# Pacing of the sample-token generator beside the prompt projections in the mixer

A Trainium2 kernel in Tile, reviewed for correctness before it was run.

## The reference

~~~python
import jax, jax.numpy as jnp
from jax import lax
import numpy as np
D_MODEL = 1024
BATCH = 1
SEQ = 512
DEPTH = 2
DEC_BATCH = 8
DEC_SEQ = 8
PAST_LEN = 4096
PAGE_SIZE = 128
D_RNN = D_MODEL
N_RNN_BLOCKS = 16
RNN_BLOCK = D_RNN // N_RNN_BLOCKS
CONV_A_WIDTH = 4
C_LRU = 8.0
D_SC = D_MODEL
CONV_B_WIDTH = 3
PROJ_COLS = D_RNN + 3 * D_SC + 2 * D_MODEL
N_KEYS = 128
N_EXPERTS = N_KEYS * N_KEYS
PEER_HEADS = 8
D_KEY = 256
D_KEY_HALF = D_KEY // 2
TOPK = 16
PEER_BLOCK = 128
EPS = 1e-6
kernel_name = "hybrid_rglru_shortconv_peer_step"
def rmsnorm(x, g):
    xf = x.astype(jnp.float32)
    var = jnp.mean(xf * xf, axis=-1, keepdims=True)
    return (xf * lax.rsqrt(var + EPS)).astype(x.dtype) * g
def modulate(h, shift, scale):
    return h * (1.0 + scale[:, None, :]) + shift[:, None, :]
def causal_depthwise_conv(x, buf, w, b):
    width = w.shape[0]
    t = x.shape[1]
    xp = jnp.concatenate([buf.astype(x.dtype), x], axis=1)
    y = xp[:, 0:t] * w[0]
    for k in range(1, width):
        y = y + xp[:, k:k + t] * w[k]
    if b is not None:
        y = y + b
    return y, xp[:, -(width - 1):]
def block_diag_linear(x, w, b):
    bsz, t, c = x.shape
    xb = x.reshape(bsz, t, N_RNN_BLOCKS, RNN_BLOCK)
    y = jnp.einsum('btnj,njk->btnk', xb, w.astype(jnp.float32))
    return y.reshape(bsz, t, c) + b.astype(jnp.float32)
def rglru(xc, h0, is_prompt, w_a, b_a, w_x, b_x, lam):
    xf = xc.astype(jnp.float32)
    r = jax.nn.sigmoid(block_diag_linear(xf, w_a, b_a))
    i = jax.nn.sigmoid(block_diag_linear(xf, w_x, b_x))
    log_a = -C_LRU * r * jax.nn.softplus(-lam.astype(jnp.float32))
    a = jnp.exp(log_a)
    mult = jnp.sqrt(-jnp.expm1(2.0 * log_a))
    t = xc.shape[1]
    if is_prompt:
        first = (jnp.arange(t) == 0)[None, :, None]
        mult = jnp.where(first, 1.0, mult)
    bterm = mult * (i * xf)
    def combine(left, right):
        a1, b1 = left
        a2, b2 = right
        return a1 * a2, a2 * b1 + b2
    a_cum, b_cum = lax.associative_scan(combine, (a, bterm), axis=1)
    h = a_cum * h0.astype(jnp.float32)[:, None, :] + b_cum
    return h.astype(xc.dtype), h[:, -1].astype(xc.dtype)
def peer(h, w_q, sub_keys, u_tab, v_tab):
    bsz, t, d = h.shape
    hf = h.reshape(-1, d)
    n = hf.shape[0]
    pad = (-n) % PEER_BLOCK
    hp = jnp.pad(hf, ((0, pad), (0, 0))).reshape(-1, PEER_BLOCK, d)
    def block(xb):
        tb = xb.shape[0]
        q = (xb @ w_q).reshape(tb, PEER_HEADS, 2, D_KEY_HALF)
        s = jnp.einsum('thpd,hpkd->thpk', q, sub_keys).astype(jnp.float32)
        sv, si = lax.top_k(s, TOPK)
        cand = sv[:, :, 0, :, None] + sv[:, :, 1, None, :]
        cand_idx = si[:, :, 0, :, None] * N_KEYS + si[:, :, 1, None, :]
        cand = cand.reshape(tb, PEER_HEADS, TOPK * TOPK)
        cand_idx = cand_idx.reshape(tb, PEER_HEADS, TOPK * TOPK)
        fv, fi = lax.top_k(cand, TOPK)
        idx = jnp.take_along_axis(cand_idx, fi, axis=-1)
        g = jax.nn.softmax(fv, axis=-1)
        ue = u_tab[idx]
        act = jax.nn.gelu(jnp.einsum('thkd,td->thk', ue, xb).astype(jnp.float32), approximate=False)
        ve = v_tab[idx]
        return jnp.einsum('thk,thkd->td', (g * act).astype(xb.dtype), ve)
    out = lax.map(block, hp)
    return out.reshape(-1, d)[:n].reshape(bsz, t, d)
def trunk_layer(x, c, buf_a, h0, buf_b, is_prompt, w_ada, b_ada, norm1, norm2, w_in,
                conv_a_w, conv_a_b, rg_w_a, rg_b_a, rg_w_x, rg_b_x, rg_lambda,
                conv_b_w, w_out, peer_w_q, peer_sub_keys, peer_u, peer_v):
    mod = c @ w_ada + b_ada
    sh1, sc1, g1, sh2, sc2, g2 = jnp.split(mod, 6, axis=-1)
    hn = modulate(rmsnorm(x, norm1), sh1, sc1)
    proj = hn @ w_in
    xa = proj[..., :D_RNN]
    o = D_RNN
    bg = proj[..., o:o + D_SC]
    cg = proj[..., o + D_SC:o + 2 * D_SC]
    xs = proj[..., o + 2 * D_SC:o + 3 * D_SC]
    o = o + 3 * D_SC
    ga = proj[..., o:o + D_MODEL]
    gb = proj[..., o + D_MODEL:o + 2 * D_MODEL]
    xa_c, new_buf_a = causal_depthwise_conv(xa, buf_a, conv_a_w, conv_a_b)
    ya, h_last = rglru(xa_c, h0, is_prompt, rg_w_a, rg_b_a, rg_w_x, rg_b_x, rg_lambda)
    u = cg * xs
    uc, new_buf_b = causal_depthwise_conv(u, buf_b, conv_b_w, None)
    yb = bg * uc
    merged = jax.nn.sigmoid(ga) * ya + jax.nn.sigmoid(gb) * yb
    x = x + g1[:, None, :] * (merged @ w_out)
    hn2 = modulate(rmsnorm(x, norm2), sh2, sc2)
    x = x + g2[:, None, :] * peer(hn2, peer_w_q, peer_sub_keys, peer_u, peer_v)
    return x, new_buf_a, h_last, new_buf_b
def setup_inputs(seed: int = 0) -> dict:
    key = jax.random.key(seed)
    ks = jax.random.split(key, 32)
    D = D_MODEL
    f32 = jnp.float32
    def nrm(k, shape, s):
        return jax.random.normal(k, shape, f32) * s
    a0 = jax.random.uniform(ks[18], (DEPTH, D_RNN), f32, 0.9, 0.999)
    a_base = a0 ** (1.0 / C_LRU)
    rg_lambda = jnp.log(a_base) - jnp.log1p(-a_base)
    return {
        'x_prompt': nrm(ks[0], (BATCH, SEQ, D), 1.0),
        'x_sample': nrm(ks[1], (DEC_BATCH, DEC_SEQ, D), 1.0),
        'c_prompt': nrm(ks[2], (BATCH, D), 1.0),
        'c_sample': nrm(ks[3], (DEC_BATCH, D), 1.0),
        'state_conv_a': nrm(ks[4], (DEPTH, DEC_BATCH, CONV_A_WIDTH - 1, D_RNN), 1.0),
        'state_h': nrm(ks[5], (DEPTH, DEC_BATCH, D_RNN), 0.5),
        'state_conv_b': nrm(ks[6], (DEPTH, DEC_BATCH, CONV_B_WIDTH - 1, D_SC), 1.0),
        'w_ada': nrm(ks[7], (DEPTH, D, 6 * D), 0.5 * D ** -0.5),
        'b_ada': nrm(ks[8], (DEPTH, 6 * D), 0.02),
        'norm1': 1.0 + nrm(ks[9], (DEPTH, D), 0.02),
        'norm2': 1.0 + nrm(ks[10], (DEPTH, D), 0.02),
        'w_in': nrm(ks[11], (DEPTH, D, PROJ_COLS), D ** -0.5),
        'conv_a_w': nrm(ks[12], (DEPTH, CONV_A_WIDTH, D_RNN), CONV_A_WIDTH ** -0.5),
        'conv_a_b': nrm(ks[13], (DEPTH, D_RNN), 0.02),
        'rg_w_a': nrm(ks[14], (DEPTH, N_RNN_BLOCKS, RNN_BLOCK, RNN_BLOCK), RNN_BLOCK ** -0.5),
        'rg_b_a': nrm(ks[15], (DEPTH, D_RNN), 0.02),
        'rg_w_x': nrm(ks[16], (DEPTH, N_RNN_BLOCKS, RNN_BLOCK, RNN_BLOCK), RNN_BLOCK ** -0.5),
        'rg_b_x': nrm(ks[17], (DEPTH, D_RNN), 0.02),
        'rg_lambda': rg_lambda,
        'conv_b_w': nrm(ks[19], (DEPTH, CONV_B_WIDTH, D_SC), CONV_B_WIDTH ** -0.5),
        'w_out': nrm(ks[20], (DEPTH, D, D), D ** -0.5),
        'peer_w_q': nrm(ks[21], (DEPTH, D, PEER_HEADS * D_KEY), D ** -0.5),
        'peer_sub_keys': nrm(ks[22], (DEPTH, PEER_HEADS, 2, N_KEYS, D_KEY_HALF), D_KEY_HALF ** -0.5),
        'peer_u': nrm(ks[23], (DEPTH, N_EXPERTS, D), D ** -0.5),
        'peer_v': nrm(ks[24], (DEPTH, N_EXPERTS, D), 0.5 * PEER_HEADS ** -0.5),
        'final_norm': 1.0 + nrm(ks[25], (D,), 0.02),
    }
def reference(x_prompt, x_sample, c_prompt, c_sample, state_conv_a, state_h, state_conv_b,
              w_ada, b_ada, norm1, norm2, w_in, conv_a_w, conv_a_b, rg_w_a, rg_b_a,
              rg_w_x, rg_b_x, rg_lambda, conv_b_w, w_out, peer_w_q, peer_sub_keys,
              peer_u, peer_v, final_norm):
    xp = x_prompt
    xs = x_sample
    bp = x_prompt.shape[0]
    buf_a_p = jnp.zeros((bp, CONV_A_WIDTH - 1, D_RNN), x_prompt.dtype)
    buf_b_p = jnp.zeros((bp, CONV_B_WIDTH - 1, D_SC), x_prompt.dtype)
    h0_p = jnp.zeros((bp, D_RNN), x_prompt.dtype)
    ca_p, hh_p, cb_p, ca_s, hh_s, cb_s = [], [], [], [], [], []
    for l in range(DEPTH):
        w = (w_ada[l], b_ada[l], norm1[l], norm2[l], w_in[l], conv_a_w[l], conv_a_b[l],
             rg_w_a[l], rg_b_a[l], rg_w_x[l], rg_b_x[l], rg_lambda[l], conv_b_w[l],
             w_out[l], peer_w_q[l], peer_sub_keys[l], peer_u[l], peer_v[l])
        xp, na, nh, nb = trunk_layer(xp, c_prompt, buf_a_p, h0_p, buf_b_p, True, *w)
        ca_p.append(na)
        hh_p.append(nh)
        cb_p.append(nb)
        xs, na, nh, nb = trunk_layer(xs, c_sample, state_conv_a[l], state_h[l],
                                     state_conv_b[l], False, *w)
        ca_s.append(na)
        hh_s.append(nh)
        cb_s.append(nb)
    y_prompt = rmsnorm(xp, final_norm)
    y_sample = rmsnorm(xs, final_norm)
    return (y_prompt, y_sample, jnp.stack(ca_p, 0), jnp.stack(hh_p, 0), jnp.stack(cb_p, 0),
            jnp.stack(ca_s, 0), jnp.stack(hh_s, 0), jnp.stack(cb_s, 0))
_drawn_inputs = setup_inputs
def setup_inputs(seed=0):
    import zlib
    import numpy as np
    out = dict(_drawn_inputs(seed))
    spreads = {}
    factors = {'norm2': 5.873, 'rg_b_a': 8.0, 'rg_b_x': 6.534, 'final_norm': 2.788}
    for name, (base, spread) in spreads.items():
        noise = np.random.default_rng([zlib.crc32(name.encode()), seed]).standard_normal(out[name].shape)
        drawn = base * np.exp(spread * noise) if base else spread * noise
        out[name] = __import__('jax').numpy.asarray(drawn.astype(out[name].dtype))
    for name, factor in factors.items():
        out[name] = (out[name] * factor).astype(out[name].dtype)
    return out
~~~

## The kernel before

This version passed the check below.

Parts that the change does not touch are left out, as marked.

~~~python
import collections
from contextlib import ExitStack
import numpy as np
import concourse.bass as bass
import concourse.tile as tile
from concourse import mybir
from concourse.masks import make_identity
from concourse._compat import with_exitstack
F32 = mybir.dt.float32
F32R = mybir.dt.float32r
BF16 = mybir.dt.bfloat16
F16 = mybir.dt.float16
I32 = mybir.dt.int32
U32 = mybir.dt.uint32
AF = mybir.ActivationFunctionType
ALU = mybir.AluOpType
AX = mybir.AxisListType
P = 128
L = 2
D = 1024
KT = D // P
NP = 512
SB, ST = 8, 8
NS = SB * ST
T = NP + NS
HA = 256
PARTS = [(0, HA), (HA, NP)]
NSEQ = 1 + SB
NEXP = 16384
TD = 384
NT = TD // P
NG = (NP - TD) // 64
NA = 72
NS_ = NA - 16
GI = 8
NCH = TD // 16
EPS = 1e-6
NEG = -3.0e38
GS = 16384.0
LEN = [16 // (a + 1) for a in range(16)]
OFF = [sum(LEN[:a]) for a in range(16)]
NC = sum(LEN)
ROWSETS = [(0, 1), (1, 2), (2, 3), (3, 4), (4, 5), (5, 8), (8, 16)]
AHEAD = 2000
NOW = 0
TROW = 1
TIES = (14, 18, 22)
PACE = 0.8
NAT = 18
ONPE = (0, 256)
SQ = 4
X1, X2, X3 = 2, 3, 5
EARLY = 20000
BOTH = 5
UAHEAD = 1
RAWS, HIS = 3, 4
ROWS = 5
XTS = 3
WORK = 9
SIDE = (3.0, 3.5)
MPUMP, QRATE, ARATE, BPUMP = 2.5, 0.0, 0.4, (3.0, 1.3)
O_BADA, O_N1, O_N2, O_CAB, O_RBA, O_RBX, O_LAM, O_CAW, O_CBW, NV = 0, 48, 56, 64, 72, 80, 88, 96, 128, 152
@with_exitstack
def hybrid_step(ctx: ExitStack, tc: tile.TileContext, xT, cT, wada, vecs, fnorm, win, wout, wq, swin, swout, swq, subk,
                rgwa, rgwx, bufa, h0, bufb, uT, vP, utab, vtab, o_y, o_ca, o_h, o_cb):
    nc = tc.nc
    V, S, G, PE, SY = nc.vector, nc.scalar, nc.gpsimd, nc.tensor, nc.sync
    cp = ctx.enter_context(tc.tile_pool(name="cp", bufs=1))
    st = ctx.enter_context(tc.tile_pool(name="st", bufs=3))
    ps = ctx.enter_context(tc.tile_pool(name="ps", bufs=2, space=bass.MemoryType.PSUM))
    dr = ctx.enter_context(tc.tile_pool(name="dr", bufs=1, space=bass.MemoryType.DRAM))
    def bank(name):
        return ps.tile([P, 512], F32, tag="bank", bufs=4, name=name)
    def small(name):
        return ps.tile([P, 512], F32, tag="small", bufs=2, name=name)
    def ubank(name):
        return ps.tile([P, 512], F32, tag="u", bufs=2, name=name)
    x = cp.tile([P, KT, T], F32, name="x")
    ss = cp.tile([P, T], F32, name="ss")
    cs = st.tile([P, KT, NSEQ], F32, tag="rows", bufs=ROWS, name="cs")
    vall = cp.tile([P, L, NV], F32, name="vall")
    vts = [vall[:, l, :] for l in range(L)]
    with tc.high_priority(offset=EARLY):
        SY.dma_start(cs, cT)
        SY.dma_start(vall, vecs)
    ident = cp.tile([P, P], F32, name="ident")
    make_identity(nc, ident)
    eye2 = cp.tile([P, 64], F32, name="eye2")
    V.tensor_tensor(out=eye2, in0=ident[:, 0:64], in1=ident[:, 64:128], op=ALU.add)
    ones = cp.tile([P, P], F32, name="ones")
    G.memset(ones, 1.0 / D)
    eps = cp.tile([P, 1], F32, name="eps")
    G.memset(eps, EPS)
    iota2 = cp.tile([P, P, 2], F16, name="iota2")
    G.iota(iota2, pattern=[[1, P], [0, 2]], base=0, channel_multiplier=0, allow_small_or_imprecise_dtypes=True)
    io16 = cp.tile([P, 16], F16, name="io16")
    V.tensor_copy(io16, iota2[:, 0:16, 0])
    offs = cp.tile([P, 16], F16, name="offs")
    doff = cp.tile([P, 16], F16, name="doff")
    for a in range(16):
        G.memset(offs[:, a:a + 1], float(OFF[a]))
        G.memset(doff[:, a:a + 1], float(OFF[a] - OFF[a - 1]) if a else 0.0)
    c32 = cp.tile([P, KT, 32], F32, name="c32")
    G.memset(c32, 0.0)
    V.tensor_copy(c32[:, :, 0:NSEQ], cs)
    sel = cp.tile([P, NSEQ], F32, name="sel")
    V.tensor_tensor(out=sel, in0=ident[:, 0:NSEQ], in1=ident[:, 32:32 + NSEQ], op=ALU.add)
    for j in (64, 96):
        V.tensor_tensor(out=sel, in0=sel, in1=ident[:, j:j + NSEQ], op=ALU.add)
    def split_blk(raw, nm):
        hi = st.tile([P, D], F32R, tag="hi", bufs=HIS, name=f"hi_{nm}")
        lo = st.tile([P, D], F32R, tag="lo", bufs=HIS, name=f"lo_{nm}")
        with tc.high_priority(offset=AHEAD):
            S.activation(hi, raw, AF.Copy)
            anchor[0] = V.tensor_tensor(out=lo, in0=raw, in1=hi.bitcast(F32), op=ALU.subtract).ins
        return hi, lo
    def load_pair(src, nm, ahead=AHEAD):
        raw = st.tile([P, 2, D], F32, tag="raw", bufs=RAWS, name=f"raw_{nm}")
        with tc.high_priority(offset=ahead):
            SY.dma_start(raw, src)
        return [raw[:, 0, :], raw[:, 1, :]]
    def mm_tokens(out, hi, lo, xh, xl, parts=((0, NP),)):
        for c0, c1 in parts:
            for k in range(KT):
                w = slice(k * P, (k + 1) * P)
                for (a, b) in ((hi, xh), (hi, xl), (lo, xh)):
                    PE.matmul(out[:, c0:c1], a[:, w], b[:, k, c0:c1],
                              start=(k == 0 and a is hi and b is xh), stop=(k == KT - 1 and a is lo))
    gtasks = collections.deque()
    credit = [0.0]
    anchor = [None]
    def pump(n):
        credit[0] += n
        while credit[0] >= 1.0 and gtasks:
            with tc.issue_after(anchor[0]):
                gtasks.popleft()()
            credit[0] -= 1.0
        credit[0] = min(credit[0], 1.0)
    mods = {}
    late = []
    def ada(l, chunks, pool=None):
        if l not in mods:
            mods[l] = cp.tile([P, 48, NSEQ], F32, tag="mod", bufs=2, name=f"mod{l}")
        for ch in chunks:
            if pool and ch >= 3:
                both = pool.tile([P, 2, D], F32, tag="both", bufs=BOTH, name=f"both{l}_{ch}")
                with tc.high_priority(offset=EARLY):
                    SY.dma_start(both, wada[l, ch])
                raw = [both[:, 0, :], both[:, 1, :]]
            else:
                raw = load_pair(wada[l, ch], f"ada{l}_{ch}", EARLY if pool else AHEAD)
            pm = small(f"pm{l}_{ch}")
            for k in range(KT):
                j = k % 4
                PE.matmul(pm[j * 32:(j + 1) * 32, 0:256], c32[:, k, :], raw[k // 4][:, j * 256:(j + 1) * 256],
                          start=(k < 4), stop=(k >= 4))
            if pool:
                S.activation(first[:, ch * 256:(ch + 1) * 256], pm[:, 0:256], AF.Copy)
                continue
            ms = st.tile([P, 256], F32, tag="rows", bufs=ROWS, name=f"ms{l}_{ch}")
            S.activation(ms, pm[:, 0:256], AF.Copy)
            settle()
            late.append(lambda l=l, ch=ch, ms=ms: bring(l, ch, 1, ms))
    def bring(l, ch, n, ms):
        pt = small(f"pt{l}_{ch}")
        for q in range(2 * n):
            PE.matmul(pt[:, q * 16:q * 16 + NSEQ], ms[:, q * P:(q + 1) * P], sel, start=True, stop=True)
        V.tensor_tensor(out=mods[l][:, 2 * ch:2 * (ch + n), :],
                        in0=pt[:, 0:32 * n].rearrange("p (q s) -> p q s", s=16)[:, :, 0:NSEQ],
                        in1=vts[l][:, O_BADA + 2 * ch:O_BADA + 2 * (ch + n)].unsqueeze(2)
                        .to_broadcast([P, 2 * n, NSEQ]), op=ALU.add)
    def settle():
        while late:
            late.pop()()
    def squares(pool, tag, k, c0, c1, nm):
        if k == 0:
            S.activation(ss[:, c0:c1], x[:, k, c0:c1], AF.Square)
        else:
            sq = pool.tile([P, T], F32, tag=tag[0], bufs=tag[1], name=f"sq{nm}_{k}_{c0}")
            S.activation(sq[:, c0:c1], x[:, k, c0:c1], AF.Square)
            V.tensor_tensor(out=ss[:, c0:c1], in0=ss[:, c0:c1], in1=sq[:, c0:c1], op=ALU.add)
    def all_squares(c0, n, sq):
        S.activation(sq[:, :, 0:n], x[:, :, c0:c0 + n], AF.Square)
        if c0 not in ONPE:
            V.tensor_reduce(out=ss[:, c0:c0 + n], in_=sq[:, :, 0:n].rearrange("p k t -> p t k"), axis=AX.X, op=ALU.add)
            sq = None
        sums[c0] = (n, sq)
    sums = {}
    def rstd(c0, c1, nm):
        parts = sorted(s for s in sums if c0 <= s < c1)
        pv = (ubank if parts else small)(f"pv{nm}_{c0}")
        for s0 in parts:
            n, sq = sums.pop(s0)
            for k in range(KT if sq is not None else 1):
# ... lines 195 to 200 left out
    def scales(pool, mod, nrm, part, nm):
        A = pool.tile([P, KT, NSEQ], F32, tag="A", bufs=1, name=f"A{nm}")
# ... lines 203 to 205 left out
    def norm_mod(A, B, nm, put, ready=False):
        for c0, c1 in PARTS:
# ... lines 208 to 211 left out
            for k in range(KT):
                tmp = st.tile([P, NP], F32, tag="rows", bufs=ROWS, name=f"nt{nm}_{k}_{c0}")
# ... lines 214 to 231 left out
    def decay_rates():
        lam = vall[:, :, O_LAM:O_LAM + KT]
        cc, cn, chf, e, z, z2 = (cp.tile([P, L, KT], F32, name=n) for n in ("cc", "cn", "chf", "e", "z", "z2"))
# ... lines 235 to 250 left out
    def mixer(l, vt, mod):
        with tc.tile_pool(name=f"hn{l}", bufs=1) as hn, tc.tile_pool(name=f"mg{l}", bufs=1) as mg:
            hnh, hnl = (hn.tile([P, KT, NP], F32R, tag=n, bufs=1, name=f"{n}{l}") for n in ("hnh", "hnl"))
            mgf = mg.tile([P, KT, NP], F32, name="mgf")
            with tc.tile_pool(name=f"mx{l}", bufs=1) as mx:
                mixer_in(l, vt, mod, mx, hnh, hnl, mgf)
            mgh, mgl = (hn.tile([P, KT, NP], F32R, tag=t, bufs=1, name=f"{n}{l}")
# ... lines 258 to 265 left out
                for c0, c1 in PARTS if pr == KT // 2 - 1 else ((0, NP),):
                    for u, k in enumerate(ks):
                        po = bank(f"po{l}_{k}_{c0}")
                        mm_tokens(po, *hl[u], mgh, mgl, ((c0, c1),))
                        V.scalar_tensor_tensor(out=x[:, k, c0:c1], in0=po[:, c0:c1], scalar=g1[:, k, 0:1],
                                               in1=x[:, k, c0:c1], op0=ALU.mult, op1=ALU.add)
                        squares(st, ("rows", ROWS), k, c0, c1, f"b{l}")
    def mixer_in(l, vt, mod, mx, hnh, hnl, mgf):
        rgs = [[mx.tile([P, P], F32, name=f"rg{l}_{n}_{m}") for m in range(2)] for n in range(4)]
        ba = mx.tile([P, KT, SB, 3], F32, name="ba")
        hz = mx.tile([P, KT, SB], F32, name="hz")
        bb = mx.tile([P, KT, SB, 2], F32, name="bb")
        ca_o = mx.tile([P, KT, NSEQ, 3], F32, name="ca_o")
        h_o = mx.tile([P, KT, NSEQ], F32, name="h_o")
        cb_o = mx.tile([P, KT, NSEQ, 2], F32, name="cb_o")
        xp = mx.tile([P, NP + 3], F32, name="xp")
        up = mx.tile([P, NP + 2], F32, name="up")
        cn, chf = (d[:, l, :] for d in decay)
        A, B = scales(mx, mod, vt[:, O_N1:O_N1 + KT], 0, f"a{l}")
        norm_mod(A, B, f"a{l}",
                 lambda k, tmp, c0, c1, shift: split_shift(hnh[:, k, c0:c1], hnl[:, k, c0:c1], tmp[:, c0:c1], shift),
                 ready=l == 0)
        for n in range(4):
            for m in range(2):
                G.memset(rgs[n][m], 0.0)
        G.memset(xp[:, 0:3], 0.0)
        G.memset(up[:, 0:2], 0.0)
        SY.dma_start(ba, bufa[l])
        SY.dma_start(hz, h0[l])
        SY.dma_start(bb, bufb[l])
        def work(nm, shape=(NP,)):
            return mx.tile([P, *shape], F32, tag="w", bufs=WORK, name=f"{nm}{l}")
        def load_rg(c, pair):
            for t_, d_ in zip(pair, (rgwa, rgwx)):
                for h in range(2):
                    SY.dma_start(t_[h * 64:(h + 1) * 64, h * 64:(h + 1) * 64], d_[l, h][:, c, :])
        chain = samples(l, vt, mod, mx, A, B, work, load_rg, rgs[2:], (ba, hz, bb), (ca_o, h_o, cb_o))
        steps = [0.0]
        def beside():
            if todo:
                ada(l, [todo.pop(0)])
            steps[0] += SIDE[l]
            while steps[0] >= 1.0:
                steps[0] -= 1.0
                if next(chain, None) is None:
                    steps[0] = -1e9
            if steps[0] < -1.0:
                pump(MPUMP)
        todo = list(range(8, 24)) if l == 0 else []
        for c in range(KT):
            blks = []
            rga, rgx = rgs[c % 2]
            load_rg(c, rgs[c % 2])
            def proj(g):
                if g % 2 == 0:
                    raw = load_pair(win[l, 3 * c + g // 2], f"wi{l}_{c}_{g}")
                    blks.extend([raw[0], raw[1]])
                hi, lo = split_blk(blks[g], f"wi{l}_{c}_{g}")
                o = bank(f"pj{l}_{c}_{g}")
                mm_tokens(o, hi, lo, hnh, hnl, PARTS if c == 0 and g < 2 else ((0, NP),))
                beside()
                return o
            def v(off, n=1):
                return vt[:, off + c * n:off + (c + 1) * n]
            pa = proj(0)
            S.activation(xp[:, 3:3 + NP], pa, AF.Copy)
            S.activation(ca_o[:, c, 0, :], xp[:, NP:NP + 3], AF.Copy)
            xc = work(f"xc{c}_")
            caw = v(O_CAW, 4)
            V.tensor_scalar(out=xc, in0=xp[:, 0:NP], scalar1=caw[:, 0:1], scalar2=v(O_CAB), op0=ALU.mult, op1=ALU.add)
            for w in range(1, 4):
                V.scalar_tensor_tensor(out=xc, in0=xp[:, w:w + NP], scalar=caw[:, w:w + 1], in1=xc,
                                       op0=ALU.mult, op1=ALU.add)
            pga = proj(1)
            sga = work(f"sga{c}_")
            S.activation(sga, pga, AF.Sigmoid)
            r = work(f"r{c}_")
            gi = work(f"gi{c}_")
            for (o, w, b) in ((r, rga, O_RBA), (gi, rgx, O_RBX)):
                pg = (small if o is r else ubank)(f"pg{l}_{c}_{b}")
                PE.matmul(pg, w, xc, start=True, stop=True)
                S.activation(o, pg, AF.Sigmoid, bias=v(b))
            pgb = proj(2)
            sgb = work(f"sgb{c}_")
            S.activation(sgb, pgb, AF.Sigmoid)
            a = work(f"a{c}_")
            S.activation(a, r, AF.Exp, scale=cn[:, c:c + 1])
            S.activation(r, r, AF.Tanh, scale=chf[:, c:c + 1])
            S.activation(r, r, AF.Sqrt)
            V.tensor_tensor(out=gi, in0=gi, in1=xc, op=ALU.mult)
            V.scalar_tensor_tensor(out=r, in0=a, scalar=1.0, in1=r, op0=ALU.add, op1=ALU.mult)
            V.memset(r[:, 0:1], 1.0)
            V.tensor_tensor(out=gi, in0=gi, in1=r, op=ALU.mult)
            V.memset(a[:, 0:1], 0.0)
            h = work(f"h{c}_")
            V.tensor_tensor_scan(out=h, data0=a, data1=gi, initial=0.0, op0=ALU.mult, op1=ALU.add)
            S.activation(h_o[:, c, 0:1], h[:, NP - 1:NP], AF.Copy)
            V.tensor_tensor(out=sga, in0=sga, in1=h, op=ALU.mult)
            pc = proj(3)
            cg = work(f"cg{c}_")
            S.activation(cg, pc, AF.Copy)
            pxs = proj(4)
            V.tensor_tensor(out=up[:, 2:2 + NP], in0=cg, in1=pxs, op=ALU.mult)
            S.activation(cb_o[:, c, 0, :], up[:, NP:NP + 2], AF.Copy)
            yb = mgf[:, c, :]
            cbw = v(O_CBW, 3)
            V.tensor_scalar(out=yb, in0=up[:, 0:NP], scalar1=cbw[:, 0:1], scalar2=None, op0=ALU.mult)
            for w in range(1, 3):
                V.scalar_tensor_tensor(out=yb, in0=up[:, w:w + NP], scalar=cbw[:, w:w + 1], in1=yb,
                                       op0=ALU.mult, op1=ALU.add)
            pb = proj(5)
            V.tensor_tensor(out=yb, in0=yb, in1=pb, op=ALU.mult)
            V.tensor_tensor(out=yb, in0=yb, in1=sgb, op=ALU.mult)
            V.tensor_tensor(out=yb, in0=yb, in1=sga, op=ALU.add)
        for _ in chain:
            pass
        settle()
        SY.dma_start(o_ca[l], ca_o)
        SY.dma_start(o_h[l], h_o)
        SY.dma_start(o_cb[l], cb_o)
    def samples(l, vt, mod, mx, A1, B1, work, load_rg, rgs, state, new):
        ba, hz, bb = state
        ca_o, h_o, cb_o = new
        cn = decay[0][:, l, :]
        grid = (KT, NS)
        def product(src, lhs, nm, put):
            acc = ubank(f"sa{l}_{nm}")
            for kk in range(KT // 2):
                raw = load_pair(src[kk], f"s{l}_{nm}_{kk}")
                for u in range(2):
                    k = 2 * kk + u
                    for r in range(2):
                        PE.matmul(acc[r * NS:(r + 1) * NS, :], lhs[:, k, :], raw[u][:, r * 512:(r + 1) * 512],
                                  start=(k == 0), stop=(k == KT - 1))
                yield 1
            tm = st.tile([P, 512], F32, tag="rows", bufs=ROWS, name=f"tm{l}_{nm}")
            S.activation(tm, acc, AF.Copy)
            pt = small(f"spt{l}_{nm}")
            for q in range(4):
                PE.transpose(pt[:, q * P:(q + 1) * P], tm[:, q * P:(q + 1) * P], ident)
            put(pt)
            yield 1
        def halves(v):
            return v.rearrange("p (r q) t -> p r q t", r=2)
        def given(pt):
            return pt.rearrange("p (q r t) -> p r q t", q=4, r=2)
        def evict(out, func):
            return lambda pt: S.activation(halves(out), given(pt), func)
        def over(v):
            return v.unsqueeze(2).to_broadcast([P, KT, NS])
        def taps(out, src, off, n):
            out4 = by_step(out)
            w = vt[:, off:off + KT * n].rearrange("p (k w) -> p k w", w=n)
            tmp = work(f"tap{off}_", grid)
            for j in range(n):
                o = out4 if j == 0 else by_step(tmp)
                V.tensor_tensor(out=o, in0=src[:, :, :, j:j + ST],
                                in1=w[:, :, j:j + 1].unsqueeze(3).to_broadcast([P, KT, SB, ST]), op=ALU.mult)
                if j:
                    V.tensor_tensor(out=out, in0=out, in1=tmp, op=ALU.add)
        if l:
            rstd(NP, T, f"as{l}")
        hs = work("hs", grid)
        norm_samples(hs, A1, B1)
        yield 1
        xs = mx.tile([P, KT, SB, ST + 3], F32, tag="sx", bufs=1, name=f"xs{l}")
        V.tensor_copy(xs[:, :, :, 0:3], ba)
        def put_xa(pt):
            for r in range(2):
                S.activation(xs[:, 4 * r:4 * r + 4, :, 3:3 + ST],
                             given(pt)[:, r].rearrange("p q (b t) -> p q b t", b=SB), AF.Copy)
        yield from product(swin[l, 0], hs, "xa", put_xa)
        S.activation(ca_o[:, :, 1:NSEQ, :], xs[:, :, :, ST:ST + 3], AF.Copy)
        xc = work("sxc", grid)
        taps(xc, xs, O_CAW, 4)
        V.tensor_tensor(out=xc, in0=xc, in1=over(vt[:, O_CAB:O_CAB + KT]), op=ALU.add)
        yield 1
        r, gi = work("sr", grid), work("sgi", grid)
        pgs = [f(f"spg{l}_{n}") for n, f in enumerate((small, ubank))]
        for c in range(KT):
            load_rg(c, rgs[c % 2])
            for m in range(2):
                PE.matmul(pgs[m][:, c * NS:(c + 1) * NS], rgs[c % 2][m], xc[:, c, :], start=True, stop=True)
        for o, pg, b in ((r, pgs[0], O_RBA), (gi, pgs[1], O_RBX)):
            V.tensor_tensor(out=o, in0=pg.rearrange("p (k t) -> p k t", k=KT), in1=over(vt[:, b:b + KT]), op=ALU.add)
            S.activation(o, o, AF.Sigmoid)
        yield 1
        V.tensor_tensor(out=r, in0=r, in1=over(cn), op=ALU.mult)
        a = work("sa", grid)
        S.activation(a, r, AF.Exp)
        S.activation(r, r, AF.Tanh, scale=-0.5)
        S.activation(r, r, AF.Sqrt)
        V.tensor_tensor(out=gi, in0=gi, in1=xc, op=ALU.mult)
        V.scalar_tensor_tensor(out=r, in0=a, scalar=1.0, in1=r, op0=ALU.add, op1=ALU.mult)
        V.tensor_tensor(out=gi, in0=gi, in1=r, op=ALU.mult)
        ah = mx.tile([P, KT, SB], F32, name="ah")
        a0, g0 = by_step(a)[:, :, :, 0], by_step(gi)[:, :, :, 0]
        V.tensor_tensor(out=ah, in0=a0, in1=hz, op=ALU.mult)
        V.tensor_tensor(out=g0, in0=g0, in1=ah, op=ALU.add)
        V.memset(a0, 0.0)
        h = work("sh", grid)
        V.tensor_tensor_scan(out=h.rearrange("p k t -> p (k t)"), data0=a.rearrange("p k t -> p (k t)"),
                             data1=gi.rearrange("p k t -> p (k t)"), initial=0.0, op0=ALU.mult, op1=ALU.add)
        S.activation(h_o[:, :, 1:NSEQ], by_step(h)[:, :, :, ST - 1], AF.Copy)
        yield 1
        sga = work("ssga", grid)
        yield from product(swin[l, 1], hs, "ga", evict(sga, AF.Sigmoid))
        V.tensor_tensor(out=h, in0=sga, in1=h, op=ALU.mult)
        sgb = work("ssgb", grid)
        yield from product(swin[l, 2], hs, "gb", evict(sgb, AF.Sigmoid))
        us = mx.tile([P, KT, SB, ST + 2], F32, tag="sx", bufs=1, name=f"us{l}")
        V.tensor_copy(us[:, :, :, 0:2], bb)
        cg = work("scg", grid)
        yield from product(swin[l, 3], hs, "cg", evict(cg, AF.Copy))
        def put_u(pt):
            for r_ in range(2):
                q = slice(4 * r_, 4 * r_ + 4)
                V.tensor_tensor(out=us[:, q, :, 2:2 + ST], in0=by_step(cg)[:, q],
                                in1=given(pt)[:, r_].rearrange("p q (b t) -> p q b t", b=SB), op=ALU.mult)
        yield from product(swin[l, 4], hs, "xs", put_u)
        S.activation(cb_o[:, :, 1:NSEQ, :], us[:, :, :, ST:ST + 2], AF.Copy)
        yb = work("syb", grid)
        taps(yb, us, O_CBW, 3)
        yield from product(swin[l, 5], hs, "bg", lambda pt: V.tensor_tensor(out=halves(yb), in0=halves(yb), in1=given(pt),
                                                                          op=ALU.mult))
        V.tensor_tensor(out=yb, in0=yb, in1=sgb, op=ALU.mult)
        V.tensor_tensor(out=yb, in0=yb, in1=h, op=ALU.add)
        yield 1
        po = work("spo", grid)
        yield from product(swout[l], yb, "wo", evict(po, AF.Copy))
        V.tensor_tensor(out=by_step(po), in0=by_step(po), in1=per_seq(mod[:, 2 * KT:3 * KT, 1:NSEQ]), op=ALU.mult)
        V.tensor_tensor(out=x[:, :, NP:T], in0=x[:, :, NP:T], in1=po, op=ALU.add)
        sq = work("ssq", grid)
        all_squares(NP, NS, sq)
        rstd(NP, T, f"bs{l}")
        h2 = work("sh2", grid)
        norm_samples(h2, *scales(mx, mod, vt[:, O_N2:O_N2 + KT], 3, f"bs{l}"))
        yield 1
        xt = st.tile([P, D], F32, tag="xt", bufs=XTS, name=f"xts{l}")
        token_rows(xt, h2, f"s{l}")
        sv, si = mx.tile([P, 8, 16], F32, name="svs"), mx.tile([P, 8, 16], U32, name="sis")
        for j in range(2):
            qt = work(f"sqt{j}_")
            yield from product(swq[l, j], h2, f"wq{j}", lambda pt: S.activation(qt, pt, AF.Copy))
            sk = st.tile([P, 4, 2, P], F32, tag="rows", bufs=ROWS, name=f"sks{l}_{j}")
            SY.dma_start(sk, subk[l, 4 * j:4 * j + 4].rearrange("m d u key -> d m u key"))
            pg = small(f"spgs{l}_{j}")
            for m in range(4):
                for u in range(2):
                    PE.matmul(pg[u * NS:(u + 1) * NS, m * P:(m + 1) * P], qt[:, m * P + u * NS:m * P + (u + 1) * NS],
                              sk[:, m, u, :], start=True, stop=True)
            sg = work(f"ssg{j}_")
            S.activation(sg, pg, AF.Copy)
            yield 1
            for m in range(4):
                topk_half(mx, sv[:, 4 * j + m, :], si[:, 4 * j + m, :], sg[:, m * P:(m + 1) * P], f"s{l}_{j}_{m}",
                          lambda us_: None)
            yield 1
        gidx, gate, dot = (cp.tile([P, 1, 4, 16], t, tag=n, bufs=1, name=f"{n}{l}")
                           for n, t in (("gidxs", I32), ("gates", F32), ("dots", F32)))
        ii, jj = (mx.tile([P, 4, 16], F32, name=n) for n in ("iis", "jjs"))
        flat = "p h k -> p (h k)"
        combine(mx, sv.rearrange("p (h a) k -> p h a k", a=2), si.rearrange("p (h a) k -> p h a k", a=2), 4, f"s{l}",
                gate[:, 0], ii.rearrange(flat), jj.rearrange(flat), lambda us_: None, wide_pool=st)
        V.scalar_tensor_tensor(out=jj, in0=ii, scalar=float(P), in1=jj, op0=ALU.mult, op1=ALU.add)
        V.tensor_scalar(out=gidx[:, 0], in0=jj, scalar1=float(l * NEXP), scalar2=None, op0=ALU.add)
        work_of = Gathered(f"s{l}", gidx, gate, dot, {0: xt})
        work_of.first(0, range(4))
        work_of.second(1, lambda g, acc: finish_samples(l, mod, acc))
        yield 1
    def finish_samples(l, mod, acc):
        pf = small(f"pfs{l}")
        for k in range(KT):
            PE.matmul(pf[:, k * 64:(k + 1) * 64], acc[:, k * P:(k + 1) * P], eye2, start=True, stop=True)
        tmp = st.tile([P, KT, SB, ST], F32, tag="rows", bufs=ROWS, name=f"fin{l}")
# ... lines 541 to 543 left out
        all_squares(NP, NS, st.tile([P, KT, P], F32, tag="rows", bufs=ROWS, name=f"sqs{l}"))
# ... lines 545 to 552 left out
    class Gathered:
        def __init__(self, nm, gidx, gate, dot, xt):
            self.nm, self.gidx, self.gate, self.dot, self.xt, self.acc = nm, gidx, gate, dot, xt, {}
        def rows_of(self, tab, nm, g, h, k):
            rt = st.tile([P, D], F32, tag="rows", bufs=ROWS, name=f"{nm}{self.nm}_{g}_{h}_{k}")
# ... lines 558 to 569 left out
        def vsum(self, g, h, k):
            vr = self.rows_of(vtab, "vr", g, h, k)
            w = self.dot[:, g, h, k:k + 1]
            if h == 0 and k == 0:
                self.acc[g] = st.tile([P, D], F32, tag="xt", bufs=XTS, name=f"acc{self.nm}_{g}")
# ... lines 575 to 584 left out
    def peer(l, vt, mod):
        g2 = mod[:, 5 * KT:6 * KT, :]
        gd = [dr.tile([P, P, 16], F32, name=f"gd{l}_{n}") for n in range(NCH)]
        ad = [dr.tile([P, 2, TD], F32, name=f"ad{l}_{n}") for n in range(NS_ // 2)]
        with tc.tile_pool(name=f"pg{l}", bufs=1) as pg:
            h2h = pg.tile([P, NT + 1, KT, P], F32R, name="h2h")
            h2l = pg.tile([P, NT + 1, KT, P], F32R, name="h2l")
            gidx, gate, dot = (cp.tile([P, NG, 4, 16], t, tag=n, bufs=1, name=f"{n}{l}")
# ... lines 593 to 611 left out
            def spilled(pr):
                ao = pg.tile([P, 2, TD], F32, tag="ao", bufs=2, name=f"ao{l}_{pr}")
# ... lines 614 to 623 left out
            sl = [pg.tile([P, 4, P], F16, name=f"sl{l}_{t}") for t in range(NT)]
            with tc.tile_pool(name=f"pa{l}", bufs=1) as pa:
                svd = [pa.tile([P, 16, 16], F32, name=f"svd{t}") for t in range(NT)]
                sid = [pa.tile([P, 16, 16], U32, name=f"sid{t}") for t in range(NT)]
                with tc.tile_pool(name=f"pq{l}", bufs=1) as pq:
                    queries(l, vt, mod, pq, h2h, h2l, svd, sid, work_of)
                work_of.second(NG, finish)
                with tc.tile_pool(name=f"pk{l}", bufs=1) as pk:
# ... lines 632 to 634 left out
            with tc.tile_pool(name=f"pc{l}", bufs=1) as pc:
                with tc.tile_pool(name=f"pr{l}", bufs=1) as pr:
                    res = phase_a(l, pg, pc, pr, sl, gd, activations, spilled)
                with tc.tile_pool(name=f"pb{l}", bufs=1) as pb:
                    phase_b(l, pg, pc, pb, g2, gd, ad, res, u_mm, h2h, h2l)
    def topk_half(pool, sv, si, sc, nm, tick):
        V.max(out=sv[:, 0:8], in_=sc)
        V.max_index(out=si[:, 0:8], in_max=sv[:, 0:8], in_values=sc)
        s2 = pool.tile([P, P], F32, tag="s2", bufs=2, name=f"s2{nm}")
# ... lines 644 to 647 left out
    def combine(pool, sv4, si4, nh, nm, gate, ii, jj, tick, gscale=None, bufs=1, wide_pool=None):
        n = nh * 16
        cand = pool.tile([P, nh, NC], F32, tag="cand", bufs=bufs, name=f"cand{nm}")
# ... lines 651 to 656 left out
        fv = pool.tile([P, nh, 16], F32, tag="fv", bufs=bufs, name=f"fv{nm}")
        fi = pool.tile([P, nh, 16], U32, tag="fi", bufs=bufs, name=f"fi{nm}")
        for h in range(nh):
            V.max(out=fv[:, h, 0:8], in_=cand[:, h, :])
            V.max_index(out=fi[:, h, 0:8], in_max=fv[:, h, 0:8], in_values=cand[:, h, :])
            c2 = pool.tile([P, NC], F32, tag="c2", bufs=2, name=f"c2{nm}_{h}")
# ... lines 663 to 666 left out
        ex = pool.tile([P, nh, 16], F32, tag="ex", bufs=bufs, name=f"ex{nm}")
        sm = pool.tile([P, nh], F32, tag="sm", bufs=bufs, name=f"sm{nm}")
        V.tensor_tensor(out=ex, in0=fv, in1=fv[:, :, 0:1].to_broadcast([P, nh, 16]), op=ALU.subtract)
        S.activation(ex, ex, AF.Exp)
        sif = pool.tile([P, nh, 2, 16], F16, tag="sif", bufs=bufs, name=f"sif{nm}")
        V.tensor_copy(sif, si4)
        dsi = pool.tile([P, nh, 16], F16, tag="dsi", bufs=bufs, name=f"dsi{nm}")
        V.tensor_copy(dsi[:, :, 0:1], sif[:, :, 0, 0:1])
        V.tensor_tensor(out=dsi[:, :, 1:16], in0=sif[:, :, 0, 1:16], in1=sif[:, :, 0, 0:15], op=ALU.subtract)
        pf = pool.tile([P, n], F16, tag="pf", bufs=bufs, name=f"pf{nm}")
        V.tensor_copy(pf, fi.rearrange("p h k -> p (h k)"))
        if wide_pool is None:
            eqpr = pool.tile([P, 2, n, 16], F16, tag="wide", bufs=bufs, name=f"eq{nm}")
        else:
            eqpr = wide_pool.tile([P, 2, n, 16], F16, tag="rows", bufs=ROWS, name=f"eq{nm}")
        eq, pr = eqpr[:, 0], eqpr[:, 1]
        t8 = pool.tile([P, n, 8], F16, tag="half", bufs=bufs, name=f"t8{nm}")
        bo = pool.tile([P, n], F16, tag="bo", bufs=bufs, name=f"bo{nm}")
# ... lines 685 to 711 left out
    def queries(l, vt, mod, pq, h2h, h2l, svd, sid, work_of):
        keep = pq.tile([P, KT, NP - TD], F32, name="keep")
        svg = pq.tile([P, NG, 8, 16], F32, name="svg")
        sig = pq.tile([P, NG, 8, 16], U32, name="sig")
# ... lines 716 to 724 left out
        for m in range(8):
            raw = load_pair(wq[l, m], f"wq{l}_{m}")
            sk = pq.tile([P, 2, P], F32, tag="sk", bufs=2, name=f"sk{l}_{m}")
            SY.dma_start(sk, subk[l, m])
            sg = pq.tile([P, NG * P], F32, tag="sg", bufs=2, name=f"sg{l}_{m}")
            sd = pq.tile([P, 2, TD], F32, tag="sd", bufs=2, name=f"sd{l}_{m}")
            qts = []
            for u in range(2):
# ... lines 733 to 741 left out
                qt = pq.tile([P, NP], F32, tag="qt", bufs=2, name=f"qt{l}_{hp}")
# ... lines 743 to 757 left out
            if m == TROW:
                for g in range(NG):
                    work_of.xt[g] = st.tile([P, D], F32, tag="xt", bufs=XTS, name=f"xt{l}_{g}")
                    token_rows(work_of.xt[g], keep[:, :, g * 64:(g + 1) * 64], f"{l}_{g}")
            if m % 2:
                h = m // 2
                ii = pq.tile([P, NG, 16], F32, tag="ii", bufs=1, name=f"iig{l}_{h}")
                jj = pq.tile([P, NG, 16], F32, tag="jj", bufs=1, name=f"jjg{l}_{h}")
# ... lines 766 to 776 left out
    def dense_slots(l, pk, svd, sid, sl, ends):
        for t in range(NT):
            ii, jj, gg, gl = (pk.tile([P, P], F32, tag=n, bufs=2, name=f"{n}d{l}_{t}") for n in ("ii", "jj", "gg", "gl"))
            gh = pk.tile([P, P], F16, tag="gh", bufs=2, name=f"ghd{l}_{t}")
# ... lines 781 to 791 left out
    def phase_a(l, pg, pc, pa, sl, gd, activations, spilled):
# ... lines 793 to 796 left out
        def gate_piece(t, ch):
            n = t * 8 + ch
            pool, tag = (pc, "at") if n % 2 and n < NAT else (pa, "stg")
            stg = pool.tile([P, P, 16], F32, tag=tag, bufs=2, name=f"stg{l}_{t}_{ch}")
            for q in range(4):
                c0 = ch * 16 + q * 4
                oh = []
                for a in range(2):
                    o = pa.tile([P, 2, P, 2], F16, tag=f"oh{a}", bufs=1 + a, name=f"oh{a}{l}_{t}_{c0}")
# ... lines 806 to 808 left out
                A = pa.tile([P, 2, 2, P, 2], F16, tag="A", bufs=2, name=f"A{l}_{t}_{c0}")
# ... lines 810 to 827 left out
        for pr in range(p0, NA // 2):
# ... lines 829 to 831 left out
            else:
                if i0 not in res:
                    res[i0] = pc.tile([P, GI, TD], F32, tag="at", bufs=2, name=f"at{l}_{i0}")
# ... lines 835 to 849 left out
    def phase_b(l, pg, pc, pb, g2, gd, ad, res, u_mm, h2h, h2l):
# ... lines 851 to 857 left out
        def meet(pair):
            i0, pr = pair
            uraw = load_pair(uT[l, i0 // 2 + pr], f"ub{l}_{i0}_{pr}")
            ao = pg.tile([P, 2, TD], F32, tag="ao", bufs=2, name=f"ao{l}_{i0 + 2 * pr}")
# ... lines 862 to 876 left out
        for n, (i0, pr) in enumerate(pairs):
# ... lines 878 to 880 left out
            if n == P // 2 - SQ:
                S.activation(pb.tile([P, 1], F32, name="spare"), eps, AF.Sqrt)
            if pr == 0:
                gt = pb.tile([P, NCH, GI, 16], F32, tag="gt", bufs=2, name=f"gt{l}_{i0}")
# ... lines 885 to 887 left out
                if i0 < NS_:
                    at = pc.tile([P, GI, TD], F32, tag="at", bufs=2, name=f"at{l}_{i0}")
# ... lines 890 to 910 left out
        ys, sq = (pb.tile([P, NT, KT, P], F32, tag="gt", bufs=2, name=f"{n_}{l}") for n_ in ("ys", "sq"))
# ... lines 912 to 930 left out
    for l in range(L):
        vt = vts[l]
        if l == 0:
            with tc.tile_pool(name="ia", bufs=1) as ia:
                first = ia.tile([P, D * 2], F32, name="first")
# ... lines 936 to 950 left out
    with tc.tile_pool(name="fp", bufs=1) as fp:
        fn = fp.tile([P, KT], F32, name="fn")
        SY.dma_start(fn, fnorm)
        y = fp.tile([P, KT, T], F32, name="y")
# ... lines 955 to 1003 left out
_OUTS = [(P, KT, T), (L, P, KT, NSEQ, 3), (L, P, KT, NSEQ), (L, P, KT, NSEQ, 2)]
def kernel(**inputs):
# ... lines 1006 to 1009 left out
    for name, a in _layout(inputs).items():
        arrays[f"in_{name}_dram"] = a
        args.append(nc.dram_tensor(f"in_{name}_dram", a.shape, mybir.dt.from_np(a.dtype), kind="ExternalInput").ap())
    for n, shape in enumerate(_OUTS):
        args.append(nc.dram_tensor(f"out_{n}_dram", shape, F32, kind="ExternalOutput").ap())
# ... lines 1015 to 1026 left out
~~~

## The change

The sample path runs as a generator that `beside()` advances after each prompt projection. The change makes each `product` one unit of work, so its four weight loads and their matmuls are emitted together and its PSUM accumulator is not held across steps. `SIDE` is lowered from (3.0, 3.5) to (1.2, 1.4), so that the shorter chain still spreads over about the same number of projections.

~~~diff
--- before.py
+++ after.py
@@ -56,9 +56,9 @@
 RAWS, HIS = 3, 4
 ROWS = 5
 XTS = 3
 WORK = 9
-SIDE = (3.0, 3.5)
+SIDE = (1.2, 1.4)
 MPUMP, QRATE, ARATE, BPUMP = 2.5, 0.0, 0.4, (3.0, 1.3)
 O_BADA, O_N1, O_N2, O_CAB, O_RBA, O_RBX, O_LAM, O_CAW, O_CBW, NV = 0, 48, 56, 64, 72, 80, 88, 96, 128, 152
 @with_exitstack
 def hybrid_step(ctx: ExitStack, tc: tile.TileContext, xT, cT, wada, vecs, fnorm, win, wout, wq, swin, swout, swq, subk,
@@ -396,9 +396,8 @@
                     k = 2 * kk + u
                     for r in range(2):
                         PE.matmul(acc[r * NS:(r + 1) * NS, :], lhs[:, k, :], raw[u][:, r * 512:(r + 1) * 512],
                                   start=(k == 0), stop=(k == KT - 1))
-                yield 1
             tm = st.tile([P, 512], F32, tag="rows", bufs=ROWS, name=f"tm{l}_{nm}")
             S.activation(tm, acc, AF.Copy)
             pt = small(f"spt{l}_{nm}")
             for q in range(4):
~~~

## The check

The check is the build for the chip, then a run in the instruction-level simulator with its race detector on. The run must end, and the outputs must be finite and agree with the reference within bounds. The ways it can end:

A. it passes
B. a data race: two accesses to the same memory (SBUF, PSUM or DRAM) that nothing orders, a PSUM bank conflict among them
C. a semaphore race: a wait that different increments can meet, or an increment or clear that is not ordered with a wait and can change what the wait sees
D. deadlock or hang: instructions wait on each other for ever, whether the build finds the cycle, the simulator stops, or the run times out
E. NaN or inf turns up in an output or on the way
F. wrong values: finite, but they differ from the reference by more than the check allows
G. a read of memory that was never written or still holds another tile's data, or an access out of bounds
H. the build refuses the kernel: no space, an operand or instruction that the hardware rules do not allow, or a check of the builder such as low-precision accumulation
I. the chip stops the program with an error

## The review, before the run

**What moves.** The arithmetic of `product` is unchanged. What changes is where each piece of `samples` falls in program order, relative to the prompt loop and to `ada(l, [todo.pop(0)])`. Tile derives dependencies from that order, so a read emitted before its write gets no dependency on it.

**Step counts.** There are nine products and eleven other yields. The chain was 9·5+11 = 56 yields and is now 9+11 = 20. At 1.2 per call layer 0 ends at call 18, against 19 before. At 1.4 layer 1 ends at about call 15, against 17. The total length is matched, but the position inside the chain is not, because products shrank from 5 steps to 1 while the other stages kept theirs.

**`mods[0]`, the place that deserves the least trust.** In layer 0, `todo = list(range(8, 24))` supplies one ada chunk per `beside()`.
- Call b emits chunk b+7. Its `settle()` runs before `late.append`, so only chunks up to b+6 have been written into `mods[0]` by `bring`.
- Chunk ch fills columns 2ch and 2ch+1.
- The chain reads `mod[:, 2 * KT:3 * KT, 1:NSEQ]` (chunks 8–11). In the same step it calls `scales(mx, mod, vt[:, O_N2:O_N2 + KT], 3, ...)`.
- By the order sh1, sc1, g1, sh2, sc2, g2, part 3 is shift in columns 24–31 and scale in columns 32–39. That needs chunks 12–19.

Before: this stage was step 41, reached at call 14 (3·13 = 39, 3·14 = 42). Chunks up to 20 were written, so 19 was in with one to spare.

After: norm 1, xa 2, taps 3, gates 4, scan 5, ga 6, gb 7, cg 8, xs 9, bg 10, merge 11, wo 12, then this stage at 13. Call 11 reaches it (1.2·11 = 13.2; rounding cannot move it to call 12). Only chunks up to 17 are written. Chunk 18 is waiting in `late`, and chunk 19 has not been computed.

Columns 36–39 of `mods[0]` are therefore read unwritten. A `settle()` in the elided lines of `scales` could not help, because chunk 19 does not exist yet. `mods[0]` sits in the outermost `cp` pool under its own tag and this is its first use, so the bytes are the simulator's NaN fill. NaN enters `A`, then `h2`, the queries, `topk_half` and the sample gather indices. Layer 1 has an empty `todo`, so this conflict is absent there.

**Other suspicions.**
- `raw`, 3 slots: a prompt pair is held across `beside()` until the odd block is split. Four or eight chain loads plus one ada load cycle through the other two slots. Each is freed by its own matmuls, which do not wait for that split. The old pacing already put four loads there. Safe.
- `u` and `small` PSUM, 2 each: `acc` is now allocated and evicted within one step, which holds it for less time. Safe.
- Tag `w`, 9 slots, layer 0: at call 9 the chain peaks at 5 (hs, h, sgb, yb, tap) beside 4 prompt tiles, making 9. Afterwards 3 chain tiles meet the prompt peak of 6, also 9. It fits.
- Tag `w`, layer 1: after call 3 the chain holds hs, xc, r, gi and the prompt reaches 6, making 10 in code order. The prompt `gi * xc` does not need `a`, so it can run first and free `xc`. Tight, but not a cycle.
- `rows`: `tm` lives inside one step and `ms` for one call (the last chunk's until the final `settle()`), as before.
- `xs`/`us` on `sx`: `us` starts at step 8 and `xs` is last read at step 3. Safe.
- Gather tasks: about one or two more pumps, roughly 77 credits in layer 0. The dots and the value rows are 64 each, so `finish_samples` should stay after the final `settle()` that writes g2.
- Matmul `start`/`stop` flags and operand shapes are unchanged.

**How it shows.** The build has no reason to refuse a partly written tile. The read itself is of unwritten memory, but the simulator marks such bytes with NaN, so the likeliest first report is a non-finite value at the layer-0 sample scales.

Chances: A 4%, B 1%, C 1%, D 5%, E 52%, F 2%, G 33%, H 1%, I 1%.

Forecast: E.

## The result

The version read memory that it had not written, or went out of bounds.

~~~text
RuntimeError: Attempt to read data for sbuf tensor mod0_168 (id: 27) accessed memory that's partially uninitialized
~~~

## The repair

A later version passed the same check. Against the failing version:

~~~diff
--- before.py
+++ after.py
@@ -296,20 +296,21 @@
         def work(nm, shape=(NP,)):
             return mx.tile([P, *shape], F32, tag="w", bufs=WORK, name=f"{nm}{l}")
         def load_rg(c, pair):
             for t_, d_ in zip(pair, (rgwa, rgwx)):
                 for h in range(2):
                     SY.dma_start(t_[h * 64:(h + 1) * 64, h * 64:(h + 1) * 64], d_[l, h][:, c, :])
         chain = samples(l, vt, mod, mx, A, B, work, load_rg, rgs[2:], (ba, hz, bb), (ca_o, h_o, cb_o))
         steps = [0.0]
         def beside():
-            if todo:
-                ada(l, [todo.pop(0)])
+            for _ in range(2):
+                if todo:
+                    ada(l, [todo.pop(0)])
             steps[0] += SIDE[l]
             while steps[0] >= 1.0:
                 steps[0] -= 1.0
                 if next(chain, None) is None:
                     steps[0] = -1e9
             if steps[0] < -1.0:
                 pump(MPUMP)
         todo = list(range(8, 24)) if l == 0 else []
         for c in range(KT):
~~~

## Why

**The fault.** In layer 0 chunks 8–23 of the `mods[0]` tile are filled one at a time by `beside()`, while the sample chain advanced by the same function reads it. The change kept one chunk per call, `ada(l, [todo.pop(0)])`, but removed the inner `yield 1` of `product` and set `SIDE = (1.2, 1.4)`. The chain's total length in calls stayed about the same. The stage that reads the second shift and scale moved earlier.

**Writes.** `todo = list(range(8, 24))`, so call b runs `ada` for chunk b+7. Inside `ada`, `settle()` comes before `late.append(...)`, so from the second call on, call b brings in only chunk b+6. `bring` writes columns `2 * ch:2 * (ch + n)` with n = 1, which is two columns per chunk.

**Read.** The stage after the `swout` product calls `scales(mx, mod, vt[:, O_N2:O_N2 + KT], 3, f"bs{l}")`. The body of `scales` is partly left out. The reference's split order puts part 3's shift in columns 24–31 and its scale in columns 32–39, which needs chunks 12–19.

**Before the change.**
- Each product took five steps, and this stage was step 41.
- At 3.0 steps per call it came in call 14 (13 calls give 39, 14 give 42).
- Chunks through 20 were written by then.

**After the change.**
- Each product takes one step, and this stage is step 13.
- At 1.2 per call it comes in call 11 (11 × 1.2 = 13.2), which is `proj(4)` of `c` = 1.
- Call 11 runs `ada` first: it brings chunk 17 and leaves chunk 18 in `late`. Chunk 19 has not been started.
- Columns through 35 are written; columns 36–39 are not.

A read of columns 32–39 then finds half written and half not. That fits the message about `mod0_168`, "accessed memory that's partially uninitialized". Because the read is emitted before those writes, no dependency makes it wait for them.

**The repair.** Only `beside()` changes: `for _ in range(2):` around `if todo:` and the `ada` call. `SIDE` and the shortened `product` stay as they were.
- Call b now runs chunks 2b+6 and 2b+7.
- Chunk 19 is computed in call 6, and the `settle()` of chunk 20 in call 7 brings it in.
- The reading stage is still in call 11, with chunks through 22 written, so the margin is about four calls.

This cures the fault: every column is written, in code order, before it is read. It does not hide it with a fill. The margin still comes from counting, since nothing ties the stage to the chunks it needs. The last chunk, 23, waits in `late` for the final `settle()`, as it did before; it lies in the g2 columns.

**Not settled.** The message names the tensor but not the instruction or the columns. That the read is in `scales` follows from the counts and the reference's order. Restoring the old yields and `SIDE` gives back the version that passed. A repair that waits explicitly for the needed chunks was not run.

## On a chip

Yes, it would do harm: the read is emitted before the writes of columns 36–39, so nothing makes it wait, and the sample scale for half of the channels would be whatever SBUF held. That value goes on through `h2` to the queries and the gather indices, so layer 0's sample path would be wrong unless those bytes happened to hold the right values, and no printed line would report it. This rests on the code; no run on a chip is shown.

## The review in hindsight

The review named the cause and worked it out before the run: "Only chunks up to 17 are written", so "Columns 36–39 of `mods[0]` are therefore read unwritten." The step that decided it was to check where each stage falls inside the chain, after noting that the total length still matched.

It chose the wrong letter, E, with G at 33%. The step that went wrong is "so the likeliest first report is a non-finite value". That assumed the read would go through and the NaN would be what the check reported. In fact the check stopped at the read of the tensor and said that its memory was partly uninitialized. The review had itself called the event a read of unwritten memory, which is the description of G, and the read comes before any value derived from it.

Its other suspicions (`raw`, `w`, the gather tasks) did no harm: the repaired version keeps the same chain pacing and passed.

## What to carry to other kernels

When a generator's yields are merged or its pace is changed, matching the total length is not enough. For each stage that reads data produced by a different stepper, recount the call in which it runs and compare that with what has been written by that call, including any write deferred by one step. Where a read is emitted before its write, Tile adds no wait for that write. In this check the read of bytes never written was reported at the read itself, not as a NaN further down; nothing shown here would report it on a chip.
